# A change to a kernel

A Trainium2 kernel in raw Bass. Each change is traced through the code before it is run; then its result is given, and at the end why.

## The inputs

From the reference program:

~~~python
D_MODEL = 2048
BATCH = 1
SEQ = 256
DEPTH = 1
DEC_BATCH = 8
DEC_SEQ = 1
PAST_LEN = 2048
PAGE_SIZE = 128
N_HEADS = 8
HEAD_DIM = 64
V_DIM = 2 * HEAD_DIM
ATTN_QK_WIDTH = N_HEADS * 2 * HEAD_DIM
ATTN_V_WIDTH = N_HEADS * V_DIM
SSM_WIDTH = D_MODEL // 2
SSM_GROUP = 16
N_GROUPS = SSM_WIDTH // SSM_GROUP
STATE_DIM = 64
D_FF = 5504
CONV_W = 3
NUM_BUCKETS = 32
MAX_EXACT = NUM_BUCKETS // 2
MAX_DISTANCE = 128
Q_BLOCK = 128
LN_EPS = 1e-5
NEG_INF = -1e30
Q_END = ATTN_QK_WIDTH
K_END = 2 * ATTN_QK_WIDTH
V_END = K_END + ATTN_V_WIDTH
U_END = V_END + SSM_WIDTH
GA_END = U_END + D_MODEL
IN_WIDTH = GA_END + D_MODEL
kernel_name = 'diffattn_s5_gated_convffn_deepnorm_step'
~~~

The reference program's inputs, by name, type and shape:

~~~text
x_prompt: float32 [1, 256, 2048]
x_sample: float32 [8, 1, 2048]
cache_k: float32 [1, 160, 128, 8, 2, 64]
cache_v: float32 [1, 160, 128, 8, 128]
state_ssm_re: float32 [1, 8, 64, 64]
state_ssm_im: float32 [1, 8, 64, 64]
state_conv: float32 [1, 8, 2, 11008]
page_table: int32 [8, 16]
rel_bias: float32 [32, 8]
w_in: float32 [1, 2048, 8192]
lambda_q1: float32 [1, 64]
lambda_k1: float32 [1, 64]
lambda_q2: float32 [1, 64]
lambda_k2: float32 [1, 64]
subln_g: float32 [1, 128]
ssm_a_re: float32 [1, 64, 64]
ssm_a_im: float32 [1, 64, 64]
ssm_log_dt: float32 [1, 64]
ssm_b_re: float32 [1, 64, 64, 16]
ssm_b_im: float32 [1, 64, 64, 16]
ssm_c_re: float32 [1, 64, 16, 64]
ssm_c_im: float32 [1, 64, 16, 64]
ssm_d: float32 [1, 1024]
w_glu: float32 [1, 1024, 1024]
w_proj_attn: float32 [1, 1024, 2048]
w_proj_ssm: float32 [1, 1024, 2048]
w_out: float32 [1, 2048, 2048]
ln1_g: float32 [1, 2048]
ln1_b: float32 [1, 2048]
w_up: float32 [1, 2048, 11008]
conv_w: float32 [1, 3, 11008]
conv_b: float32 [1, 11008]
w_down: float32 [1, 5504, 2048]
ln2_g: float32 [1, 2048]
ln2_b: float32 [1, 2048]
~~~

## The kernel

This version passes the check below. Parts that the changes do not touch are left out, as marked.

~~~python
from contextlib import ExitStack
import numpy as np
import concourse.bass as bass
from concourse import mybir
ALU = mybir.AluOpType
ACT = mybir.ActivationFunctionType
AX = mybir.AxisListType
F32 = mybir.dt.float32
I32 = mybir.dt.int32
F32R = mybir.dt.float32r
P = 128
D = 2048
T = 256
B = 8
N = T + B
H = 8
HD = 64
PAGES = 16
POOL_PAGES = 160
KW = H * 2 * HD
SW = 1024
G = 64
S = 64
C = 16
# ... lines 25 to 27 left out
KT = D // P
HT = SW // P
NB = 32
SLOTS = 4
K_PLACES = 5
# ... lines 33 to 64 left out
def wait(eng, sem, value):
    if isinstance(value, int) and value <= 0:
        return
    eng.wait_ge(sem, value)
# ... lines 69 to 75 left out
    def wait(self, n=None):
        wait(self.eng, self.sem, self.base + (self.n if n is None else n))
    def enter(self, i, first, per):
        self.outer, self.per = self.base + self.n, per
# ... lines 80 to 84 left out
def in_pairs(kind, first, end):
    return [((kind, i), (kind, i + 1)) for i in range(first, end, 2)]
# ... lines 87 to 94 left out
GROUPS += in_pairs("g", 28, 30) + in_pairs("glu", 0, HT) + in_pairs("g", 30, 32)
SLOT_ORDER = [what for group in GROUPS for what in group]
SLOT = {what: n for n, what in enumerate(SLOT_ORDER)}
CHUNKS, CHUNK, FREED_BY = [], {}, []
for _group in GROUPS:
    _k_tiles = HT if _group[0][0] == "glu" else KT
    _n_chunks = _k_tiles * len(_group) // KT
    for _c in range(_n_chunks):
        CHUNK[_group[0], _c] = len(CHUNKS)
# ... lines 104 to 109 stand in the diff
    MAIL_ORDER += [("v_rows", _i), ("max_rows", _i), ("max", _i), ("sums", _i)] + ([("combine", _i - 1)] if _i else [])
    MAIL_ORDER += [("p_diff", _i)] + ([("k_rows", _i + 1)] if _i + 1 < H else [])
MAIL_ORDER += [("attention", H - 1), ("kv_sample", 0), ("combine", H - 1), ("prompt_states", 0), ("sample_states", 0)]
MAIL = {what: n for n, what in enumerate(MAIL_ORDER)}
# ... lines 114 to 119 left out
SPLIT_UP, SPLIT_DOWN = OUT - PROJ0, UP - PROJ0
def build(nc, a, out, scratch):
    with ExitStack() as ctx:
# ... lines 123 to 128 left out
        ring = sb("weight_ring", SLOTS * KT * P)
# ... lines 130 to 138 left out
        page_no = sb("page_numbers", B * PAGES, I32, rows=1)
        def overlay(*parts):
            with ExitStack() as stage:
                placed = [stage.enter_context(nc.sbuf_tensor(name, [P, cols], F32)) for name, cols in parts]
            return [t for t, (name, _) in zip(placed, parts) if not name.startswith("skip")]
        GATES = 2 * KT * N
        s_lo, m_hi, m_lo, a_hi, w_hi, a_lo, w_lo, s_hi = overlay(
            ("skip_x_gates", KT * N + GATES), ("ssm_lo", HT * N), ("skip1", 704), ("merged_hi", KT * N),
            ("merged_lo", KT * N), ("att_hi", HT * N), ("skip2", 888), ("weights_hi", 2 * KT * P), ("skip3", 32),
            ("att_lo", HT * N), ("skip4", HT * N), ("weights_lo", 2 * KT * P), ("ssm_hi", HT * N))
        h_hi, hid_hi, hid_lo, h_lo, late = overlay(
            ("h_hi", KT * N), ("hidden_hi", FT * N), ("hidden_lo", FT * N), ("skip5", 4136), ("h_lo", KT * N),
            ("skip_weights_lo", 2 * KT * P), ("ffn_scratch", 2144))
# ... lines 152 to 161 stand in the diff
            def cut(cols):
                at[0] += cols
                assert at[0] <= end, (at[0], end)
                return tensor[:, at[0] - cols:at[0]]
            return cut
        xt = work[:, 0:KT * N]
        gate = work[:, 4224:12672]
        k_all = work[:, 12672:14784]
        glu = work[:, 12672:14784]
        big = work[:, 15488:26840]
        v_pages = work[:, 15488:19584]
        q_b = [work[:, 19712 + 1024 * i:20736 + 1024 * i] for i in range(2)]
        BIAS = 23936
        bias = [work[:, BIAS + 256 * j:BIAS + 256 * (j + 1)] for j in range(2)]
        k_more = work[:, BIAS + 512:BIAS + 1536]
        mats = work[:, 26936:31032]
        att = work[:, 31064:33176]
        yg = work[:, 33176:35288]
        k_pages = work[:, 35288:39384]
        cut = cutter(work, 14784, 15488)
        o_rows, times, q_rows, xf = cut(256), cut(T), cut(P), cut(2 * PAIRS)
        cut = cutter(work, 21760, 23936)
        score = [cut(288) for _ in range(2)] + [work[:, 12384:12672]]
        s_sb, ax0, sums, w_new = cut(768), cut(512), cut(256), cut(64)
        qk_new, qk_smp = work[:, 19584:19648], work[:, 19648:19712]
        cut = cutter(work, 26048, 26936)
        v_t, v_rows, k_rows = [cut(T), work[:, BIAS + 1536:BIAS + 1792]], cut(T), cut(T)
        cut = cutter(work, 39384, 41496)
        tab = [cut(768) for _ in range(2)]
        p_diff_t = cut(384)
        cut = cutter(work, 41496, 42000)
# ... lines 193 to 202 stand in the diff
        xs_new, u_mask, y_mask = work[:, 19712:20224], work[:, 20224:20480], work[:, 20480:20736]
        xf_rows, xs_rows, kvs_rows = work[:, 20736:20992], work[:, 20992:21504], work[:, 21504:21760]
        gelu_t = work[:, 26936:29048]
        sq_prompt = work[:, 23936:25984]
        state_rows, par_rows, ln_rows = (work[:, 35288:37336], work[:, 37336:37848], work[:, 37848:38360])
        sq_sample, root_sample = times[:, 0:64], times[:, 64:128]
        mask4, signs, bias_nw = small[:, 320:324], small[:, 352:368], small[:, 432:496]
        bank = [ctx.enter_context(nc.psum_tensor(f"bank{i}", [P, 512], F32)) for i in range(8)]
        def chunk_weight(g, k, m):
            first = g % SLOTS * KT * P + (k * len(CHUNKS[g][0]) + m) * P
            return ring[:, first:first + P]
        def slot3(j, k0, k1):
            return ring[:, (j * KT + k0) * P:(j * KT + k1) * P].rearrange("p (k m) -> p k m", m=P)
        def rounded(t, k, width=N):
            return t[:, k * width:(k + 1) * width].bitcast(F32R)
        def weight(t, m, k):
# ... lines 219 to 236 stand in the diff
            return ring4[:, n % 4 * KW:(n % 4 + 1) * KW]
        def key_page(n):
            j = n % K_PLACES
            return k_more if j == 4 else k_pages[:, j * KW:(j + 1) * KW]
# ... lines 241 to 247 left out
        u3 = yg.rearrange("p (t n) -> p t n", t=HT)
        MT = mats.rearrange("p (t c) -> p t c", t=HT)
        fcut = cutter(late, 0, 2144)
        acc = [fcut(N) for _ in range(4)]
        th = [fcut(N) for _ in range(2)]
        up10 = fcut(2 * 10 * UP_PAIRS)
        up_rows = fcut(P)[0:2 * 10 * UP_PAIRS]
        lcut = cutter(work, 23936, 26048)
# ... lines 256 to 267 left out
        Y_CHUNKS = [(0, 0, 2), (0, 1, 3), (0, 2, 4), (1, 0, 1), (0, 3, 0), (1, 1, 7), (2, None, 6), (1, 2, 2), (1, 3, 3)]
# ... lines 269 to 272 left out
        ring_in = sems(*(f"weights_in{j}" for j in range(SLOTS)))
        k_in = sems(*(f"k_in{j}" for j in range(K_PLACES)))
# ... lines 275 to 282 left out
        rel_ready, const_ready, mt_zero, bpad_zero, times_ready = sems(
            "rel_ready", "constants_ready", "matrices_zeroed", "b_padding_zeroed", "times_ready")
        xs_tr, xs_copied, first_w_in = sems("x_sample_transposed", "x_sample_copied", "first_weights_in")
        xh_ready, xl_ready, zh_ready, zh_used, zl_ready = sems(
# ... lines 287 to 290 left out
        s5_tr, s5_used, s5_act, s5_dve = sems("s5_transposed", "s5_copied", "s5_act_steps", "s5_dve_steps")
        lam_exp, acc_zero = sems("lambda_exp", "pv_sums_zeroed")
        pool_c, dve_c, act_c = sems("pool_chain", "dve_chain", "act_chain")
        slot_done, z_read, zv_read = sems("m_tiles_done", "m_tiles_read_by_act", "m_tiles_read_by_dve")
# ... lines 295 to 332 left out
        def load_weights(eng, g):
            group, c = CHUNKS[g]
            w, col = weights_of(group[0])
            width, rows, j = P * len(group), KT * P // len(group), g % SLOTS
            eng.dma_start(ring[:, j * KT * P:(j + 1) * KT * P].rearrange("p (k m) -> p k m", m=width),
                          w[c * rows:(c + 1) * rows, col:col + width].rearrange("(k p) m -> p k m", p=P)
                          ).then_inc(ring_in[j], 16)
        @block.sync
        def _(sp):
            def load_slot(n, j, *parts, split=False):
                if split:
                    sp.wait_ge(wl_ready, n - SLOTS - PROJ0 + 1)
                else:
                    sp.wait_ge(slot_done, FREED_BY[len(CHUNKS) - SLOTS + j] + 1)
                k0 = 0
                for w, rows, col in parts:
                    src = w[0:rows, bass.ds(col, P)].rearrange("(k p) m -> p k m", p=P)
                    sp.dma_start(slot3(j, k0, k0 + rows // P), src).then_inc(ring_in[j], 16)
# ... lines 351 to 357 left out
            first = CHUNKS[0][0]
# ... lines 359 to 398 left out
            sp.dma_start(bass.AP(scratch.tensor, TOEP_AT, [[384, H], [1, 384]]), toep_rows[0:H, :]).then_inc(toep_out, 16)
# ... lines 400 to 407 left out
            def load_page(cache, n, place, arrived):
                at = sp.value_load(page_no[0:1, n:n + 1], min_val=0, max_val=POOL_PAGES - 1)
                sp.dma_start(place, cache[bass.ds(at, 1)].rearrange("o p k -> (o p) k")).then_inc(arrived, 16)
            def load_keys(b, p):
                n = PAGES * b + p
                wait(sp, k_free, 2 * (n - K_PLACES) + 2)
                load_page(ck, n, key_page(n), k_in[n % K_PLACES])
# ... lines 415 to 421 left out
            def store_rows(h, name, rows, stored):
                sp.wait_ge(mail_read, MAIL[name[0] + "_rows", h] + 1)
                sp.dma_start(out[name].rearrange("(c p) k -> p c k", p=P)[:, :, h * P:(h + 1) * P],
# ... lines 425 to 431 stand in the diff
            sp.dma_start(bass.AP(scratch.tensor, 0, [[P, H], [KW, B], [1, P]]), q_rows[0:64, :]).then_inc(q_out, 16)
            sp.wait_ge(q_out, 16)
            load_query(0)
# ... lines 435 to 444 stand in the diff
                             "N0", "N1", "V13", "N2", "N3", "N4"):
                    kind, p = what[0], int(what[1:]) if what[1:].isdigit() else 0
                    if kind == "K":
                        load_keys(i + 1, p)
                    elif kind == "N" and i + 2 < B:
                        load_keys(i + 2, p)
                    elif kind == "V" and (i or p > 3):
                        load_values(i, p)
                    elif kind == "P" and i:
                        load_values(i - 1, p)
                    elif kind == "Q" and i + 2 < B:
                        load_query(i + 2)
                    elif what == "Bias":
                        load_bias(i + 1)
                    elif what == "Sk":
                        store_rows(i, "k_prompt", k_rows, k_stored)
                    elif what == "Sv":
# ... lines 462 to 523 left out
            def load_down(i, o):
                k0, k1 = DOWN_PARTS[o % 3]
                j = (UP + o) % SLOTS
                sp.wait_ge(wl_ready, i * 12 + SPLIT_DOWN + o - SLOTS + 1)
                src = w_down[k0 * P:k1 * P, bass.ds(i * 4 * P + o // 3 * P, P)].rearrange("(k p) m -> p k m", p=P)
                sp.dma_start(slot3(j, 0, k1 - k0), src).then_inc(ring_in[j], 16)
# ... lines 530 to 538 left out
            for first, name in ((0, "ln2_g"), (32, "ln2_g"), (64, "ln2_b"), (96, "ln2_b")):
                for dst, c0 in ((late_par[first:first + 2, 0:1536], 0), (work[first:first + 2, 41216:41728], 1536)):
                    cols = dst.shape[1]
                    sp.dma_start(dst, a[name][:, c0:c0 + cols].to_broadcast([2, cols])).then_inc(rows_in2, 16)
# ... lines 543 to 559 left out
        def _(pool):
# ... lines 561 to 573 left out
            pool.memset(b_pad[:, :], 0.0).then_inc(bpad_zero, 1)
            pool.memset(MT[:, :, 256:512], 0.0).then_inc(mt_zero, 1)
            def fractions(n):
                turns, whole_turns, part = (tab[n % 2][:, k * 256:(k + 1) * 256] for k in range(3))
                pool.wait_ge(tv_ready, n + 1)
                ch.did(pool.tensor_scalar(whole_turns, turns, 1.5 * 2 ** 23, -1.5 * 2 ** 23, ALU.add, ALU.add))
                ch.wait()
                pool.tensor_tensor(part, turns, whole_turns, ALU.subtract).then_inc(tf_ready, 1)
            def products(b, p):
# ... lines 583 to 585 left out
                pool.wait_ge(k_in[n % K_PLACES], 16 * (n // K_PLACES + 1))
# ... lines 587 to 589 left out
            fractions(0)
            fractions(1)
            for p in range(PAGES):
                if p == 1:
# ... lines 594 to 602 stand in the diff
                        fractions(4 * i + 6)
                    if p == 5:
                        fractions(4 * i + 7)
                    if p == 11 and i + 2 < HT:
                        fractions(4 * i + 8)
                    if p == 14 and i + 2 < HT:
                        fractions(4 * i + 9)
# ... lines 610 to 614 left out
            def divide(k):
                if k == 0:
                    pool.wait_ge(first_centred, 1)
                elif k >= 4:
                    ch.wait(centred[k])
                pool.tensor_tensor(xtile(k), xtile(k), std_sb[0], ALU.mult).then_inc(norm_ready, 1)
            def h_low(k):
                pool.wait_ge(hn_ready, k + 1)
                cols = slice(k * N, (k + 1) * N)
                pool.tensor_tensor(h_lo[:, cols].bitcast(F32R), h_tmp[k % 4], h_hi[:, cols], ALU.subtract).then_inc(h_ready, 1)
# ... lines 625 to 640 left out
            pool.memset(work[:, 41216:41728], 0.0).then_inc(rows_zero, 1)
# ... lines 642 to 654 left out
        def _(pe):
# ... lines 656 to 663 left out
            def x_columns(j):
                pe.wait_ge(x_piece[j], 16)
                for k in range(4 * j, 4 * j + 4):
                    at = bank[(2, 3, 6, 7)[k % 4]]
# ... lines 668 to 690 left out
            def z_group(group, at={}):
                n, tiles = SLOT[group[0]], y_tiles if group[0][0] == "glu" else x_tiles
                per, step, done = KT // len(group), len(tiles) // 4, 0
                for c in range(len(tiles) // per):
                    g = CHUNK[group[0], c]
                    pe.wait_ge(ring_in[g % SLOTS], 16 * (g // SLOTS + 1))
                    for m in range(len(group)):
                        if c == 0:
                            wait(pe, z_read, n + m - 1)
                        for k in range(c * per, (c + 1) * per):
                            last = pe.matmul(bank[(n + m) % 2][:, 0:N], chunk_weight(g, k - c * per, m), tiles[k],
                                             start=(k == 0), stop=(k == len(tiles) - 1))
                            if k == len(tiles) - 1:
                                last.then_inc(slot_done, 1)
                            done += 1
                            if done % step == 0 and done // step in at:
                                at[done // step]()
            def z_groups(groups, at={}):
                first = 0
# ... lines 710 to 712 left out
            def z_tile(*group):
                z_group(group)
            def split_group(group, at={}):
                n, step = SLOT[group[0]], 0
                for c in range(2):
                    g = CHUNK[group[0], c]
                    pe.wait_ge(zh_ready, g - 1)
                    for m in range(2):
                        if c == 0:
                            wait(pe, z_read, n + m - 1)
                        for k in range(8):
                            w, dst = w_rounded(g)[:, k, m * P:(m + 1) * P].bitcast(F32R), bank[(n + m) % 2][:, 0:N]
                            pe.matmul(dst, w, x_rounded(8 * c + k), start=(c == 0 and k == 0), stop=False)
                            last = pe.matmul(dst, w, x_rest(8 * c + k), start=False, stop=False)
                        if m == 1:
                            last.then_inc(zh_used, 1)
                        step += 1
                        if step in at:
                            at[step]()
                    pe.wait_ge(zl_ready, g - 1)
                    for m in range(2):
                        for k in range(8):
                            last = pe.matmul(bank[(n + m) % 2][:, 0:N], w_rest(g)[:, k, m * P:(m + 1) * P].bitcast(F32R),
# ... lines 736 to 741 stand in the diff
            posted = [0]
            def post(what):
                assert MAIL[what] == posted[0], what
                wait(pe, mail_read, posted[0])
                posted[0] += 1
            def first_products(m, k0, k1):
                for k in range(k0, k1):
                    last = pe.matmul(bank[m][:, 0:N], chunk_weight(k // 8, k % 8, m), x_tiles[k], start=(k == 0), stop=(k == KT - 1))
                if k1 == KT:
                    last.then_inc(slot_done, 1)
# ... lines 752 to 763 left out
            pe.wait_ge(ring_in[0], 16)
# ... lines 765 to 768 left out
            pe.wait_ge(ring_in[1], 16)
# ... lines 770 to 787 left out
            def c_columns(k):
# ... lines 789 to 791 left out
                for t in range(2):
                    for r in range(2):
                        at = r * 1024 + (2 * k + t) * P
                        last = transpose(bank[4 + k][:, (2 * t + r) * P:(2 * t + r + 1) * P], c_rows[:, at:at + P])
                last.then_inc(s5_tr, 1)
            def scan_rows():
                pe.wait_ge(s5_dve, 3)
                pe.wait_ge(s5_used, 1)
# ... lines 800 to 805 left out
            def first_states():
                pe.wait_ge(s5_used, 2)
# ... lines 808 to 811 left out
            def b_columns(k):
                pe.wait_ge(s5_dve, 4)
                pe.wait_ge(s5_used, 3 + k)
                for t in range(2):
                    for r in range(2):
                        at = r * 1024 + (2 * k + t) * P
# ... lines 818 to 820 left out
            def bu(t, p):
                n = 4 * t + p
                if p == 0:
                    pe.wait_ge(s5_used, 10)
                    pe.wait_ge(z_read, SLOT["u", t] + 1)
# ... lines 826 to 831 left out
            def cx(t, p):
# ... lines 833 to 836 left out
                for r in range(2):
                    at = (2 + r) * P + 32 * p
# ... lines 839 to 841 left out
            def scores(h, blk, j):
# ... lines 843 to 845 left out
                elif blk:
                    pe.wait_ge(z_read, SLOT["k", h] + 1)
# ... lines 848 to 859 left out
            def values_to_rows(h):
                post(("v_rows", h))
                pe.wait_ge(z_read, SLOT["v", h] + 1)
# ... lines 863 to 898 left out
                        {2: first_states, 5: lambda: b_columns(0), 6: lambda: b_columns(1), 7: lambda: b_columns(2),
                         8: lambda: b_columns(3)})
            def query_rows():
# ... lines 902 to 908 stand in the diff
            bu(0, 2)
# ... lines 910 to 917 stand in the diff
                for j in range(2):
# ... lines 919 to 925 stand in the diff
                    pe.wait_ge(um_ready, 1)
                    pe.wait_ge(sc_read, 2 * (H - 1))
                for t in range(t0, t0 + 2):
# ... lines 929 to 942 left out
            def outputs_and_inputs(t, first):
                cx(t, first)
# ... lines 945 to 955 left out
            for i in range(H - 1):
                t, whole = i + 1, i + 2 < HT
# ... lines 958 to 962 left out
                at = {2: lambda: (values_to_rows(i), pages_pv(i - 1, 12, 13)),
# ... lines 964 to 1007 left out
            pe.wait_ge(xs_ready, 4 * HT)
# ... lines 1009 to 1045 left out
            def products(m, off, sums, width=N, between=None):
# ... lines 1047 to 1061 left out
                last.then_inc(slot_done, 1)
# ... lines 1063 to 1065 left out
            pe.wait_ge(z_read, PROJ0 - 1)
# ... lines 1067 to 1069 left out
            def proj(i):
                for j in range(4):
                    if j == 1:
                        pe.wait_ge(z_read, PROJ0)
# ... lines 1074 to 1170 left out
        def _(act):
            ch = Chain(act, act_c)
            def copy(dst, src, scale=1.0):
                return act.activation(dst, src, ACT.Copy, scale=scale)
            def row(k):
                return s5_rows[0:PAIRS, k * P:(k + 1) * P]
            for k in range(1, KT, 2):
                act.wait_ge(tr, k + 1)
                copy(xtile(k)[:, 0:T], bank[(2, 3, 6, 7)[k % 4]][:, 0:T]).then_inc(x_act, 1)
            def round_weights(g):
                act.wait_ge(ring_in[g % SLOTS], 16 * (g // SLOTS + 1))
# ... lines 1182 to 1187 stand in the diff
            act.wait_ge(xs_copied, 1)
            act.wait_ge(x_dve, KT // 2)
            act.wait_ge(x_act, KT // 2)
            for k in range(KT):
                copy(x_rounded(k), xtile(k)).then_inc(xh_ready, 1)
            round_weights(2)
            def evict(what):
                kind, i = what
                n = SLOT[what]
                src = bank[n % 2][:, 0:N]
                act.wait_ge(slot_done, n + 1)
                if kind == "q":
                    copy(head_of(att, i), src).then_inc(z_read, 1)
                elif kind == "k":
                    copy(head_of(k_all, i), src).then_inc(z_read, 1)
                elif kind == "u":
                    copy(head_of(yg, i), src).then_inc(z_read, 1)
                elif kind == "v":
                    wait(act, mail, MAIL["v_rows", i - 2] + 1 if i > 1 else 0)
                    copy(v_smp[:, 8 * i:8 * i + 8], src[:, T:N])
                    copy(v_t[i % 2], src[:, 0:T]).then_inc(z_read, 1)
                elif kind == "g":
                    act.activation(gate[:, i * N:(i + 1) * N], src, ACT.Tanh, scale=0.5).then_inc(z_read, 1)
                else:
                    act.activation(glu[:, i * N:(i + 1) * N], src, ACT.Tanh, scale=0.25).then_inc(z_read, 1)
                if n in FREES and FREES[n] + SLOTS < len(CHUNKS):
                    load_weights(act, FREES[n] + SLOTS)
# ... lines 1215 to 1219 left out
                act.wait_ge(mail, taken[0] + 1)
                taken[0] += 1
            def setup_copy(n, dst, src):
                act.wait_ge(tr, KT + n + 1)
                copy(dst, src).then_inc(tr_used, 1)
            def turns(n):
                act.wait_ge(s5_used, 5)
                act.wait_ge(times_ready, 1)
                wait(act, xs_ready, n - 1)
                act.activation(tab[n % 2][:, 0:256], times, ACT.Identity, scale=scan_par[:, PAIRS + n:PAIRS + n + 1]
                               ).then_inc(tv_ready, 1)
            def rotation(n):
                cos, neg_sin, sin = (tab[n % 2][:, k * 256:(k + 1) * 256] for k in range(3))
                act.wait_ge(tf_ready, n + 1)
                ch.did(act.activation(cos, sin, ACT.Abs))
                ch.did(act.activation(neg_sin, sin, ACT.Sin, scale=-TWO_PI_DOWN))
                ch.wait()
                act.activation(cos, cos, ACT.Sin, scale=-TWO_PI_DOWN, bias=small[:, 4:5])
                act.activation(sin, sin, ACT.Sin, scale=TWO_PI_DOWN).then_inc(tab_ready, 1)
            def final_states(n):
                act.wait_ge(xs_ready, n + 1)
                copy(xf.rearrange("p (r q) -> p r q", r=2)[:, :, n],
                     x_st[n % 2].rearrange("p (r n) -> p r n", r=2)[:, :, T - 1]).then_inc(xf_read, 1)
            def exps(h, blk):
                act.wait_ge(sc_read, 2 * h + (1 if blk else 2))
                first, width = (0, T) if blk else (512, P)
                for j in range(2):
                    k = 2 * (1 - blk) + j
                    cols = s_sb[:, first + j * width:first + (j + 1) * width]
# ... lines 1249 to 1254 left out
            def key_rows(h):
                take(("k_rows", h))
                wait(act, k_stored, 16 * h)
                copy(k_rows, bank[2][:, 0:T]).then_inc(mail_read, 1)
            def value_rows(h):
                take(("v_rows", h))
                wait(act, v_stored, 16 * h)
                copy(v_rows, bank[2][:, 0:T]).then_inc(mail_read, 1)
            def p_diff_copy(h):
                take(("p_diff", h))
                copy(p_diff_t, bank[2][:, 0:384]).then_inc(mail_read, 1)
            def attention(h):
                take(("attention", h))
                copy(head_of(att, h, T), bank[2][:, 0:T]).then_inc(mail_read, 1)
            def sums_copy(b):
                take(("sums", b))
                copy(sums[:, 32 * b:32 * b + 32], bank[2][:, 0:32]).then_inc(mail_read, 1)
# ... lines 1272 to 1275 left out
            def copy_sums(b):
                act.wait_ge(v_used, PAGES * (b + 1))
                wait(act, mail, MAIL["combine", b - 1] + 1 if b else 0)
                copy(o_rows, bank[5][:, 0:2 * P]).then_inc(o_copied, 1)
# ... lines 1280 to 1287 left out
            setup_copy(0, toep_rows[0:H, :], bank[4][0:H, 0:384])
            act.wait_ge(tr, KT + 2)
            for first, end in ((0, PAGES - 1), (PAGES - 1, PAGES)):
                far = bank[5][:, (first > 0) * H:(first > 0) * H + H]
                last = copy(bias_pg[:, first * 16:end * 16].rearrange("p (g h j) -> p g h j", h=H, j=2),
                            far.unsqueeze(1).unsqueeze(3).to_broadcast([P, end - first, H, 2]))
# ... lines 1294 to 1296 left out
            evict(("q", 2))
            evict(("q", 3))
            round_weights(5)
            round_weights(6)
            evict(("q", 4))
            evict(("q", 5))
            round_weights(7)
# ... lines 1304 to 1309 stand in the diff
            copy(qk_smp.rearrange("p (h b) -> p h b", h=H), att3[:, :, T:N]).then_inc(smp_ready, 1)
            turns(0)
            turns(1)
            take(("q_rows", 0))
            copy(q_rows[0:64, :], bank[2][0:64, 0:P], HD ** -0.5).then_inc(mail_read, 1)
            rotation(0)
            evict(("u", 0))
            rotation(1)
            final_states(0)
            turns(2)
            evict(("k", 0))
            final_states(1)
            turns(3)
            rotation(2)
            evict(("k", 1))
            rotation(3)
            final_states(2)
            turns(4)
            evict(("k", 2))
# ... lines 1329 to 1343 stand in the diff
                            bank[2 + 2 * j][:, 0:64].rearrange("p (h b) -> p h b", h=H), HD ** -0.5)
            last.then_inc(mail_read, 1)
            evict(("v", 0))
            key_rows(0)
            for i in range(H - 1):
                t, whole = i + 1, i + 2 < HT
                tiles = [what for group in ROUNDS[i] for what in group]
# ... lines 1351 to 1355 left out
                rotation(4 * t + 2)
                if not whole:
                    evict(tiles[0])
                turns(4 * t + 3)
                final_states(4 * t + 1)
                if whole:
                    evict(tiles[0])
# ... lines 1363 to 1393 left out
            act.wait_ge(y_ready, HT)
            act.wait_ge(ys_ready, 1)
            act.wait_ge(cs_done, HT // 2)
# ... lines 1397 to 1429 left out
            copy(conv_state[:, 30 * FT:32 * FT], bank[3][:, 8 * FT + 4 * KT:10 * FT + 4 * KT]).then_inc(late_read, 1)
            take(("kv_sample", 0))
            copy(kvs_rows[0:64, :], bank[2][0:64, 0:T]).then_inc(mail_read, 1)
            combined(B - 1)
            take(("prompt_states", 0))
            copy(xf_rows[0:PAIRS, :], bank[2][0:PAIRS, 0:2 * P]).then_inc(mail_read, 1)
            take(("sample_states", 0))
            copy(xs_rows, bank[2][:, :]).then_inc(mail_read, 1)
            def high(g, off, branch=False, k_tiles=KT):
                g, j = g + off // SLOTS, off % SLOTS
                base = 16 * (len(CHUNKS) // SLOTS)
                act.wait_ge(ring_in[j], (g + 1) * 32 + base if branch else (g + 1) * 16 + base + 16 * 4)
# ... lines 1442 to 1461 left out
            def deviation(ln):
# ... lines 1463 to 1465 left out
                if ln:
                    scaled_y(KT - 1)
                    copy(stats[0:64].bitcast(F32R), bank[7][0:64, 0:N], -1.0).then_inc(stats_hi, 1)
                else:
                    copy(mean_y[ln], bank[7][:, 0:N], -1.0).then_inc(mean_copied, 1)
# ... lines 1471 to 1498 left out
            def up_rows_copy(i, pairs):
                act.wait_ge(upt_done, i + 1)
                wait(act, upr_stored, 64 * i)
                copy(up_rows[0:20 * pairs], bank[4][0:20 * pairs, 0:P]).then_inc(upt_read, 1)
            first_tails = up10.rearrange("p (v r q) -> p v r q", v=2, q=UP_PAIRS)
            for t in range(2 * UP_PAIRS):
# ... lines 1505 to 1508 left out
                act.wait_ge(slot_done, OUT + t + 1)
                copy(w_cols[v], bank[t % 4][:, N:NW]).then_inc(wc_ready, 1)
# ... lines 1511 to 1517 left out
                copy(first_tails[:, v, :, q], bank[t % 4][:, T - 2:N]).then_inc(tap0, 1)
# ... lines 1519 to 1523 left out
            def up(i, pairs):
                tails = up10[:, 0:20 * pairs].rearrange("p (v r q) -> p v r q", v=2, q=pairs)
                for q in range(pairs):
                    wait(act, hid_ready, UP_PAIRS * i + q - 1)
                    for v in range(2):
# ... lines 1529 to 1531 left out
                        act.wait_ge(slot_done, OUT + 12 * i + t + 1)
# ... lines 1533 to 1535 left out
                        copy(tails[:, v, :, q], bank[t % 4][:, T - 2:N]).then_inc(tap0, 1)
# ... lines 1537 to 1544 left out
            first = SPLIT_DOWN // 4
# ... lines 1546 to 1574 left out
            copy(stats[64:P].bitcast(F32R), std_sb[1][64:P]).then_inc(stats_hi, 1)
            act.wait_ge(rstd_ready, 2)
            for n in range(0, len(Y_CHUNKS), 2):
                c, _, b = Y_CHUNKS[n]
# ... lines 1579 to 1583 left out
        def _(dve):
# ... lines 1585 to 1598 left out
                if k == 2:
                    dve.wait_ge(xs_tr, 1)
                    dve.tensor_copy(x3[:, :, T:N], bank[4][:, 0:P].rearrange("p (k b) -> p k b", b=B)).then_inc(xs_copied, 1)
            def rest_of_weights(g):
# ... lines 1603 to 1608 stand in the diff
                dve.tensor_tensor(x_rest(k), xtile(k), x_rounded(k).bitcast(F32), ALU.subtract).then_inc(xl_ready, 1)
            rest_of_weights(2)
            dve.wait_ge(rows_in, 48)
            dve.wait_ge(s5_act, 1)
# ... lines 1613 to 1619 left out
            link(dve.tensor_copy(whole[0:PAIRS], t_im))
            link(dve.tensor_copy(tmp, whole[0:PAIRS]))
            link(dve.tensor_tensor(turns, t_im, tmp, ALU.subtract))
# ... lines 1623 to 1646 left out
            for k in range(4):
                dve.wait_ge(s5_tr, 1 + k)
                src = bank[4 + k][:, :].rearrange("p (t r q g c) -> p t r q g c", t=2, r=2, q=4, g=2)
                dst = MT[:, 2 * k:2 * k + 2, 256:512].rearrange("p t (r q g c) -> p t r q g c", r=2, q=4, g=2)
# ... lines 1651 to 1656 left out
                last.then_inc(s5_used, 1)
# ... lines 1658 to 1660 left out
            dve.tensor_copy(scan_par[:, :], bank[4][:, 0:7 * PAIRS]).then_inc(s5_used, 1)
            rest_of_weights(6)
            dve.wait_ge(s5_used, 5)
# ... lines 1664 to 1667 left out
            for r, ((x, y), op) in enumerate((((fr, fi), ALU.subtract), ((fi, fr), ALU.add))):
                ch.did(dve.tensor_tensor(w0, b_re, x, ALU.mult))
                link(dve.tensor_tensor(w1, b_im, y, ALU.mult))
                for g in range(2):
                    rows = slice(64 * g, 64 * g + 64)
                    dst = b_pad[rows, r * 1024:(r + 1) * 1024].rearrange("p (q c) -> p q c", c=2 * C)[:, :, g * C:(g + 1) * C]
                    last = dve.tensor_tensor(dst, w0[rows], w1[rows], op)
# ... lines 1675 to 1681 left out
            dve.tensor_copy(x0[:, :], bank[5][:, :]).then_inc(s5_used, 1)
            dve.wait_ge(lam_in, 6 * 16)
            lam = small[:, 64:64 + 4 * HD].rearrange("p (m k d) -> p m k d", m=2, k=2)
            prod = lam_prod.rearrange("p (m d) -> p m d", m=2)
            link(dve.tensor_tensor(prod, lam[:, :, 0, :], lam[:, :, 1, :], ALU.mult))
            dve.tensor_reduce(small[:, 26:28], prod, AX.X, ALU.add).then_inc(s5_dve, 2)
            for k in range(4):
# ... lines 1689 to 1694 stand in the diff
            dve.wait_ge(lam_exp, 1)
            link(dve.tensor_tensor(small[:, 25:26], small[:, 29:30], small[:, 28:29], ALU.subtract))
            link(dve.tensor_scalar(small[:, 25:26], small[:, 25:26], -LAM_INIT, None, ALU.add))
            ch.did(dve.tensor_scalar(small[:, 30:31], small[:, 24:25], 1.0 - LAM_INIT, None, ALU.mult))
# ... lines 1699 to 1703 left out
            x0r, x0i = (x0[:, r * 256:(r + 1) * 256].rearrange("p (b q) -> p b q", b=B) for r in range(2))
            xar, xai = (ax0[:, r * 256:(r + 1) * 256].rearrange("p (b q) -> p b q", b=B) for r in range(2))
            xtr, xti = (ax_tmp[:, r * 256:(r + 1) * 256].rearrange("p (b q) -> p b q", b=B) for r in range(2))
# ... lines 1707 to 1739 left out
            def maxima(h, blk):
# ... lines 1741 to 1744 left out
                first, width = (0, T) if blk else (512, P)
# ... lines 1746 to 1792 left out
            def shift(b):
                dve.wait_ge(mail, MAIL["max", b] + 1)
                s3 = score[b % 3][:, 0:272].rearrange("p (g c) -> p g c", c=16)
                dve.tensor_tensor(s3, s3, bank[2][:, 0:16].unsqueeze(1).to_broadcast([P, PAGES + 1, 16]),
                                  ALU.subtract).then_inc(mail_read, 1)
# ... lines 1798 to 1808 left out
            def reduce_pages(b, *pages):
                if b < B:
                    for p in pages:
                        reduce_page(b, p)
            states(0, 0)
            states(0, 1)
            reduce_pages(0, 0, 1)
            states(0, 2, lambda: reduce_page(0, 2))
            reduce_pages(0, 3, 4)
# ... lines 1818 to 1827 stand in the diff
            for i in range(H - 1):
                t, b = i + 1, i + 1
                page_max(i)
# ... lines 1831 to 1836 left out
                if i == H - 2:
                    u_new = u3[:, :, T:N].unsqueeze(2).to_broadcast([P, HT, 4, B])
                    mask = mask4.unsqueeze(1).unsqueeze(3).to_broadcast([P, HT, 4, B])
                    dve.wait_ge(z_read, SLOT["u", HT - 1] + 1)
                    dve.tensor_tensor(u_mask.rearrange("p (t q b) -> p t q b", t=HT, q=4), u_new, mask, ALU.mult
# ... lines 1842 to 1853 left out
                if i == H - 2:
                    dve.wait_ge(bs_done, HT // 2)
# ... lines 1856 to 1860 left out
                if i == H - 2:
                    reduce_pages(b, 12, 13)
                    dve.wait_ge(cs_done, HT // 2)
# ... lines 1864 to 1898 left out
            dve.wait_ge(z_read, SLOT["v", H - 1] + 1)
# ... lines 1900 to 1913 left out
            dve.wait_ge(z_read, SLOT["glu", HT - 1] + 1)
# ... lines 1915 to 1917 left out
            dve.tensor_tensor(s_lo[:, :].bitcast(F32R), glu, s_hi[:, :], ALU.subtract).then_inc(ssm_ready, 1)
# ... lines 1919 to 1924 left out
            def low(m, off, k_tiles=KT):
                dve.wait_ge(wh_ready, m + 1)
                dve.wait_ge(slot_done, PROJ0 + m - 1)
                cols = slice((off % 2) * KT * P, (off % 2) * KT * P + k_tiles * P)
                dve.tensor_tensor(w_lo[:, cols].bitcast(F32R), slot3(off % SLOTS, 0, k_tiles).rearrange("p k m -> p (k m)"),
                                  w_hi[:, cols], ALU.subtract).then_inc(wl_ready, 1)
            def merge(i):
                for j in range(4):
# ... lines 1933 to 1936 left out
                    dve.wait_ge(slot_done, PROJ0 + n + 1)
# ... lines 1938 to 1947 left out
                    dve.tensor_tensor(m_lo[:, bass.ds(n * N, N)].bitcast(F32R), one, m_hi[:, bass.ds(n * N, N)],
                                      ALU.subtract).then_inc(merged_ready, 1)
# ... lines 1950 to 1959 left out
            def low_sum(n):
                dve.wait_ge(gh_ready, n + 1)
                dve.scalar_tensor_tensor(gy_lo[:, n * NW:n * NW + N].bitcast(F32R), xtile(n), ln_par[:, n:n + 1],
                                         gy_hi[:, n * NW:n * NW + N], ALU.mult, ALU.subtract).then_inc(gy_ready, 1)
            def add_tile(ln, n, count):
# ... lines 1965 to 1982 left out
                dve.wait_ge(slot_done, count)
                dve.tensor_tensor(tile, tile, bank[n % 2][:, 0:N], ALU.add).then_inc(zv_read, 1)
                dve.wait_ge(zv_read, LN_BASE[ln] + n + 1)
                if n == 1:
                    dve.wait_ge(first_mean, ln + 1)
                    for k in range(2):
                        dve.tensor_tensor(xtile(k), xtile(k), c, ALU.subtract).then_inc(shifted, 1)
# ... lines 1990 to 1995 left out
            def deviation(ln):
                dve.wait_ge(var_done, ln + 1)
                dve.wait_ge(msq_ready, ln + 1)
                dve.tensor_tensor(std_sb[ln], bank[5][:, 0:N], mean_sq[ln], ALU.subtract).then_inc(var_ready, 1)
                if not ln:
                    dve.wait_ge(mean_copied, 1)
                    first = x3[:, 0:4, :]
# ... lines 2003 to 2013 left out
            dve.tensor_tensor(gy_cols[1].bitcast(F32R), ln1, gy_cols[0], ALU.subtract).then_inc(gy_ready, 1)
# ... lines 2015 to 2083 left out
            dve.tensor_tensor(stats[96:P].bitcast(F32R), std_sb[1][96:P], stats[96:P], ALU.subtract).then_inc(stats_ready, 1)
# ... lines 2085 to 2089 left out
            for n in range(1, len(Y_CHUNKS), 2):
                c, _, b = Y_CHUNKS[n]
# ... lines 2092 to 2118 left out
    for name, shape, _ in _OUTS:
# ... lines 2120 to 2124 left out
~~~

## The check

Each version is built for the chip and then run in the instruction-level simulator with its race detector on. The run must end, and the outputs must be finite and agree with the reference within bounds. A version can fail by a data race, a semaphore race, a deadlock, NaN or inf, wrong values, a read of memory that it has not written, or a refusal by the build. The simulator fills memory that was never written with NaN and refuses most reads of bytes that still belong to an earlier tile.

## Change 1, to the kernel above

~~~diff
--- before.py
+++ after.py
@@ -104,6 +104,9 @@
         FREED_BY.append(SLOT[_group[_c - _n_chunks]])
         CHUNKS.append((_group, _c))
 FREES = {n: g for g, n in enumerate(FREED_BY)}
+LATE_GROUPS = [(("u", 0),), (("k", 6), ("k", 7)), (("u", 1),), (("v", 0),)]
+EARLY = CHUNK[("u", 0), 0] - CHUNK[("q", 2), 0]
+LATE = [g for g, (group, _) in enumerate(CHUNKS) if group in LATE_GROUPS]
 MAIL_ORDER = [("q_rows", 0), ("new_scores", 0), ("k_rows", 0)]
 for _i in range(H):
     MAIL_ORDER += [("attention", _i - 1)] if _i else []
@@ -152,10 +155,9 @@
         NW = N + 2
         gy_hi, gy_lo = overlay(("skip_x_and_hidden", KT * N + 6 * N), ("scaled_sums_hi", KT * NW), ("scaled_sums_lo", KT * NW))
         norm_rows, norm_stats = overlay(("skip_to_h_lo", 31064), ("norm_rows", D), ("skip6", 13 * N - D), ("norm_stats", 2 * N))
-        xq_hi_0, wq_hi, wq_lo_0, xq_lo_0, wq_lo_1, xq_lo_1, xq_hi_1 = overlay(
-            ("skip_to_k", 12672), ("xq_hi_0", HT * N), ("skip7", 704), ("wq_hi", 2 * KT * P), ("wq_lo_0", KT * P), ("skip8", 128),
-            ("xq_lo_0", HT * N), ("skip9", 3064), ("wq_lo_1", 2 * KT * P), ("skip10", 5920), ("xq_lo_1", HT * N),
-            ("skip11", 320), ("xq_hi_1", HT * N))
+        xq_hi, xq_lo, wq_hi, wq_lo_0, wq_lo_1 = overlay(
+            ("skip_x", KT * N), ("xq_hi", KT * N), ("xq_lo", KT * N), ("skip7", 2816), ("wq_hi", 2 * KT * P),
+            ("wq_lo_0", KT * P), ("skip8", 5304), ("wq_lo_1", 2 * KT * P))
         work = sb("work", 42000)
         def cutter(tensor, start, end):
             at = [start]
@@ -193,10 +195,10 @@
         bias_pg, new_sc, v_smp = cut(256), cut(P), cut(64)
         cut = cutter(late_par, 0, 1784)
         rot, x_st, scan_par = cut(512), [cut(512) for _ in range(2)], cut(7 * PAIRS)
-        cut = cutter(work, 4224, 12672)
-        c_rows, b_work, b_pad, x0_rows, toep_rows, x0, lam_prod, whole, ax_tmp = (
-            cut(2 * HT * P), cut(2048), cut(2048), cut(512), cut(384), cut(512), cut(P), cut(P), cut(512))
-        whole = whole.bitcast(I32)
+        c_rows, b_work, b_pad = work[:, 36952:39000], work[:, 12672:14720], work[:, 39384:41432]
+        cut = cutter(work, 22048, 23936)
+        x0, ax_tmp, _, x0_rows, lam_prod, whole = cut(512), cut(512), cut(32), cut(512), cut(P), cut(P)
+        toep_rows, whole = k_more[:, 0:384], whole.bitcast(I32)
         s5_rows = yg
         x_rows = work[:, 15488:15488 + 3 * D].rearrange("p (c d) -> p c d", c=3)
         table = k_pages[0:NB + 1, 0:OH_COLS]
@@ -219,18 +221,24 @@
             return rounded(t, (m % 2) * KT + k, P)
         def xtile(k):
             return xt[:, k * N:(k + 1) * N]
-        def x_half(halves, k):
-            return halves[k // HT][:, k % HT * N:(k % HT + 1) * N].bitcast(F32R)
         def x_rounded(k):
-            return x_half((xq_hi_0, xq_hi_1), k)
+            return xq_hi[:, k * N:(k + 1) * N].bitcast(F32R)
         def x_rest(k):
-            return x_half((xq_lo_0, xq_lo_1), k)
+            return xq_lo[:, k * N:(k + 1) * N].bitcast(F32R)
         def w_rounded(g):
             return wq_hi[:, g % 2 * KT * P:(g % 2 + 1) * KT * P].rearrange("p (k m) -> p k m", m=2 * P)
         def w_rest(g):
             if g % 2 == 0:
                 return wq_lo_1[:, :].rearrange("p (k m) -> p k m", m=4 * P)[:, :, 0:2 * P]
             return wq_lo_0[:, :].rearrange("p (k m) -> p k m", m=2 * P)
+        def half_chunk(tensor, first, part):
+            return tensor[:, first + part * KT * P // 2:first + (part + 1) * KT * P // 2]
+        def late_hi(part):
+            return half_chunk(wq_hi, 0, part)
+        def late_lo(part):
+            return half_chunk(wq_hi, KT * P, part)
+        def ring_half(e, part):
+            return half_chunk(ring, LATE[e] % SLOTS * KT * P, part)
         def ring_chunk(g):
             return ring[:, g % SLOTS * KT * P:(g % SLOTS + 1) * KT * P].rearrange("p (k m) -> p k m", m=2 * P)
         def page(ring4, n):
@@ -425,7 +433,7 @@
                              rows.rearrange("p (c d) -> p c d", c=2)).then_inc(stored, 16)
             sp.wait_ge(page_in, 16)
             sp.wait_ge(tr_used, 3)
-            sp.wait_ge(slot_done, H)
+            sp.wait_ge(s5_used, 4)
             for p in range(K_PLACES):
                 load_keys(0, p)
             sp.wait_ge(mail_read, MAIL["q_rows", 0] + 1)
@@ -435,10 +443,11 @@
             load_query(1)
             for p in range(K_PLACES, PAGES):
                 load_keys(0, p)
+            for p in range(K_PLACES):
+                load_keys(1, p)
+            sp.wait_ge(slot_done, SLOT["v", 0] + 1)
             for p in range(4):
                 load_values(0, p)
-            for p in range(K_PLACES):
-                load_keys(1, p)
             for i in range(H - 1):
                 for what in ("Sk", "P14", "P15", "V0", "K5", "V1", "K6", "Sv", "V2", "K7", "V3", "Bias", "K8", "Q", "V4", "K9",
                              "V5", "K10", "V6", "K11", "V7", "V8", "K12", "V9", "K13", "V10", "K14", "V11", "K15", "V12",
@@ -594,9 +603,11 @@
                     fractions(2)
                 if p == 3:
                     fractions(3)
+                if p == 9:
+                    fractions(4)
+                if p == 11:
+                    fractions(5)
                 products(0, p)
-            fractions(4)
-            fractions(5)
             for i in range(H):
                 for p in range(PAGES if i + 1 < B else 0):
                     if p == 3:
@@ -736,6 +747,41 @@
                                              x_rounded(8 * c + k), start=False, stop=(c == 1 and k == 7))
                         if c == 1:
                             last.then_inc(slot_done, 1)
+                        step += 1
+                        if step in at:
+                            at[step]()
+            def late_group(group, at={}):
+                n, step = SLOT[group[0]], 0
+                per = KT // len(group)
+                for c in range(len(group)):
+                    e = LATE.index(CHUNK[group[0], c])
+                    final = c == len(group) - 1
+                    for part in range(2):
+                        pe.wait_ge(zh_ready, EARLY + 2 * e + part + 1)
+                        w = late_hi(part).rearrange("p (k m) -> p k m", k=per // 2)
+                        for m in range(len(group)):
+                            dst = bank[(n + m) % 2][:, 0:N]
+                            if c == 0 and part == 0:
+                                wait(pe, z_read, n + m - 1)
+                            for k in range(per // 2):
+                                x = c * per + part * per // 2 + k
+                                rounded_w = w[:, k, m * P:(m + 1) * P].bitcast(F32R)
+                                pe.matmul(dst, rounded_w, x_rounded(x), start=x == 0, stop=False)
+                                last = pe.matmul(dst, rounded_w, x_rest(x), start=False, stop=False)
+                        last.then_inc(zh_used, 1)
+                        step += 1
+                        if step in at:
+                            at[step]()
+                    for part in range(2):
+                        pe.wait_ge(zl_ready, EARLY + 2 * e + part + 1)
+                        w = late_lo(part).rearrange("p (k m) -> p k m", k=per // 2)
+                        for m in range(len(group)):
+                            for k in range(per // 2):
+                                x = c * per + part * per // 2 + k
+                                last = pe.matmul(bank[(n + m) % 2][:, 0:N], w[:, k, m * P:(m + 1) * P].bitcast(F32R),
+                                                 x_rounded(x), start=False, stop=x == KT - 1)
+                            if final and part:
+                                last.then_inc(slot_done, 1)
                         step += 1
                         if step in at:
                             at[step]()
@@ -902,7 +948,7 @@
                 post(("q_rows", 0))
                 pe.wait_ge(smp_ready, 1)
                 transpose(bank[2][0:64, 0:P], qk_smp).then_inc(mail, 1)
-            z_group((("u", 0),), {1: query_rows})
+            late_group((("u", 0),), {1: query_rows})
             z_group((("k", 0), ("k", 1)), {1: lambda: (bu(0, 0), bu(0, 1))})
             cx(0, 0)
             cx(0, 1)
@@ -910,8 +956,8 @@
             bu(0, 3)
             z_tile(("k", 2), ("k", 3))
             z_group((("k", 4), ("k", 5)), {4: lambda: (cx(0, 2), cx(0, 3))})
-            z_tile(("k", 6), ("k", 7))
-            z_tile(("u", 1))
+            late_group((("k", 6), ("k", 7)))
+            late_group((("u", 1),))
             def new_scores():
                 post(("new_scores", 0))
                 pe.wait_ge(qk_ready, 1)
@@ -919,7 +965,7 @@
                     rows = slice(64 * j, 64 * j + 64)
                     last = pe.matmul(bank[2 + 2 * j][:, 0:64], ones[rows, :], qk_new[rows, :], start=True, stop=True)
                 last.then_inc(mail, 1)
-            z_group((("v", 0),), {2: new_scores})
+            late_group((("v", 0),), {2: new_scores})
             keys_to_rows(0)
             def sample_bu(t0):
                 if t0 == 0:
@@ -1182,6 +1228,12 @@
                 wait(act, zh_used, g - 3)
                 wait(act, zl_ready, g - 3)
                 copy(w_rounded(g).bitcast(F32R), ring_chunk(g)).then_inc(zh_ready, 1)
+            def round_late(e):
+                act.wait_ge(ring_in[LATE[e] % SLOTS], 16 * (LATE[e] // SLOTS + 1))
+                for part in range(2):
+                    act.wait_ge(zh_used, EARLY + 2 * e + part - 1)
+                    act.wait_ge(zl_ready, EARLY + 2 * e + part - 1)
+                    copy(late_hi(part).bitcast(F32R), ring_half(e, part)).then_inc(zh_ready, 1)
             act.wait_ge(rows_in, 48)
             act.wait_ge(const_ready, 7)
             act.activation(small[0:PAIRS, 2:4], small[0:PAIRS, 0:2], ACT.Exp).then_inc(s5_act, 1)
@@ -1304,6 +1356,7 @@
             act.wait_ge(lam_in, 6 * 16)
             act.wait_ge(s5_dve, 6)
             act.activation(small[:, 28:30], small[:, 26:28], ACT.Exp).then_inc(lam_exp, 1)
+            round_late(0)
             evict(("q", 6))
             evict(("q", 7))
             act.wait_ge(z_read, SLOT["q", H - 1] + 1)
@@ -1329,15 +1382,19 @@
             evict(("k", 3))
             final_states(3)
             turns(5)
+            round_late(1)
             evict(("k", 4))
             evict(("k", 5))
+            round_late(2)
             evict(("k", 6))
-            rotation(4)
             evict(("k", 7))
+            round_late(3)
             act.wait_ge(z_read, SLOT["k", H - 1] + 1)
             copy(qk_smp.rearrange("p (h b) -> p h b", h=H), k_all3[:, :, T:N]).then_inc(smp_ready, 1)
+            rotation(4)
+            round_late(4)
+            evict(("u", 1))
             rotation(5)
-            evict(("u", 1))
             take(("new_scores", 0))
             for j in range(2):
                 last = copy(new_sc.rearrange("p (b h j) -> p j h b", h=H, j=2)[:, j],
@@ -1603,6 +1660,17 @@
                 dve.wait_ge(zh_ready, g - 1)
                 wait(dve, zh_used, g - 2 if g > 3 else 0)
                 dve.tensor_tensor(w_rest(g).bitcast(F32R), ring_chunk(g), w_rounded(g), ALU.subtract).then_inc(zl_ready, 1)
+            def rest_of_late(e):
+                for part in range(2):
+                    dve.wait_ge(zh_ready, EARLY + 2 * e + part + 1)
+                    if e == 0:
+                        dve.wait_ge(zh_used, 6)
+                    elif e == 2:
+                        dve.wait_ge(zh_used, EARLY + 2 * e + 1)
+                    else:
+                        dve.wait_ge(slot_done, {1: SLOT["u", 0], 3: SLOT["k", H - 1], 4: SLOT["u", 1]}[e] + 1)
+                    dve.tensor_tensor(late_lo(part).bitcast(F32R), ring_half(e, part), late_hi(part), ALU.subtract
+                                      ).then_inc(zl_ready, 1)
             dve.wait_ge(times_ready, 1)
             for k in range(KT):
                 dve.wait_ge(xh_ready, k + 1)
@@ -1689,6 +1757,7 @@
                 dve.wait_ge(s5_tr, 7 + k)
                 dve.tensor_copy(MT[:, 2 * k:2 * k + 2, 0:256],
                                 bank[4 + (6 + k) % 4][:, :].rearrange("p (t c) -> p t c", t=2)).then_inc(s5_used, 1)
+            rest_of_late(0)
             dve.wait_ge(s5_used, 10)
             dve.wait_ge(s5_tr, 10)
             dve.memset(bank[5][:, 0:2 * P], 0.0).then_inc(acc_zero, 1)
@@ -1818,10 +1887,17 @@
             states(0, 3, lambda: reduce_page(0, 5))
             reduce_pages(0, 6, 7, 8, 9)
             y_out(0)
-            reduce_pages(0, 10, 11, 12, 13, 14, 15)
+            rest_of_late(1)
+            reduce_pages(0, 10)
+            rest_of_late(2)
+            reduce_pages(0, 11)
+            rest_of_late(3)
             dve.wait_ge(z_read, SLOT["k", H - 1] + 1)
             dve.tensor_tensor(qk_new.rearrange("p (h b) -> p h b", h=H), att3[:, :, T:N], k_all3[:, :, T:N],
                               ALU.mult).then_inc(qk_ready, 1)
+            reduce_pages(0, 12)
+            rest_of_late(4)
+            reduce_pages(0, 13, 14, 15)
             dve.wait_ge(mail_read, MAIL["new_scores", 0] + 1)
             sc2 = new_sc.rearrange("p (x j) -> p x j", j=2)
             link(dve.tensor_tensor(sc2, sc2, bias_nw.unsqueeze(2).to_broadcast([P, B * H, 2]), ALU.add))
~~~

### Trace

1. Hunks, in order.
 - Constants: `LATE_GROUPS`, `EARLY`, `LATE` list the chunks of u0, k6/k7, u1 and v0.
 - Overlay: `xq_hi`, `xq_lo`, `wq_hi`, `wq_lo_0`, `wq_lo_1` are placed anew.
 - Cuts: `c_rows`, `b_work`, `b_pad`, `x0`, `ax_tmp`, `x0_rows`, `lam_prod`, `whole`, `toep_rows` move.
 - Helpers: `x_rounded`, `x_rest`, `late_hi`, `late_lo`, `ring_half`.
 - SP: the key loads wait `s5_used` 4 instead of `slot_done` H. `load_keys(1, ...)` moves ahead, and the first value loads wait `slot_done` of v0.
 - Pool: `fractions(4)` and `fractions(5)` move to p = 9 and 11.
 - PE: `late_group` replaces four plain groups; it touches banks 0/1, `zh_used` and `slot_done`.
 - ACT: `round_late(0..4)` is added and `rotation(4)` moves.
 - DVE: `rest_of_late(0..4)` is added, 1 to 4 of them among page reductions.

2. Overlay addresses, with KT*N = 4224. `xq_hi` is 4224..8448 and `xq_lo` is 8448..12672. After 2816, `wq_hi` is 15488..19584 and `wq_lo_0` is 19584..21632. After 5304, `wq_lo_1` is 26936..31032. The last three are where they were. `gate` (4224..12672) shares bytes with the x halves. Does a "g" eviction overwrite x too early? An eviction waits `slot_done` of its own g tile, and PE completes matmuls in order. The printed PE code runs the v0 late group, the last reader of the halves, before the rounds. That closes on `act.wait_ge(slot_done, n + 1)`.

3. Chunk numbers. q0/q1 use chunks 0 and 1, and `split_group` takes 2 to 7 for q2..q7, by `zh_ready, g - 1` and `round_weights(2)` to `(7)`. u0 is chunk 8 and `EARLY` = 6. `LATE` holds five chunks: u0, two for k6/k7, u1 and v0.

4. Semaphore counts of the late path.
 - e = 0: ACT waits `zh_used` 5 then 6, and posts `zh_ready` 7 and 8. DVE waits `zh_ready` 7 and 8 and `zh_used` 6, and posts `zl_ready` 7 and 8. PE waits 7 and 8 on each.
 - e = 2: ACT waits 9 then 10. `zh_used` 9 and 10 come from e = 1's high products, which need no eviction beyond k4 and k5, both placed earlier on ACT.
 - e = 4: ACT waits 13 then 14, which e = 3 supplies; PE runs u1 after `evict(("k", 7))` is possible.
 DVE for e = 2 waits `zh_used` EARLY+5 = 11. Does it protect `late_lo` from e = 1's low products? `zh_used` 11 is posted by part 0 of e = 2, after those products in PE order, and PE completes in order. ACT needs only 10 for part 1 of e = 2, so no cycle forms.

5. Could the moved Pool work hang? `fractions(4)` needs `tv_ready` 5 from `turns(4)`, and `fractions(5)` needs 6 from `turns(5)`. Both stand on ACT before `round_late(1)`. DVE reaches `reduce_pages(0, 10)` after `rest_of_late(1)`, whose `zh_ready` ACT posts without needing page 10. No cycle appears.

6. New constants' places. `b_work` 12672..14720 lies on `k_all`; its readers finish before DVE posts `s5_dve`, and ACT has waited `s5_dve` 6 before `evict(("k", 0))`. `x0_rows` 23104..23616 equals `ax0`; `x0` 22048..22560 lies over `score[1]` and `s_sb`, which are for later work. `c_rows` 36952..39000 lies in key places 1 to 3; the new `sp.wait_ge(s5_used, 4)` covers four `c_columns` transposes, whose results DVE copied. `toep_rows` sits in `k_more`; the lines after its store are left out, so the order against `load_keys(0, 4)` is not settled.

7. `b_pad` = `work[:, 39384:41432]`. The cutter at 39384 gives `tab[0]` = 39384..40152, `tab[1]` = 40152..40920 and `p_diff_t` = 40920..41304. Previously `b_pad` lay in 8320..10368, away from both tables. Who still reads `b_pad` when the tables are first written?
 Reads: `b_columns(k)` takes columns `r * 1024 + (2 * k + t) * P`. For k = 3, r = 0 that is 768..1024, so work 40152..40408. For r = 1 it is 41176..41432.
 Writes: `turns(1)` writes `tab[1][:, 0:256]`, which is 40152..40408. This is an exact overlap with `b_columns(3)`.

8. Which group carries `b_columns(3)`? The call's head is left out, but the dictionary reads `5: b_columns(0)` to `8: b_columns(3)`. `b_columns(0)` waits `s5_dve` 4, posted after DVE fills `b_pad`, which follows `rest_of_weights(6)`. That waits `zh_used` g-2 = 4, which chunk 5 posts at step 6 of the q4/q5 group. Hanging `b_columns(0)` at step 5 of that group would block itself. The next statement on PE after the `query_rows` definition is the u0 group, so the carrier is q6/q7.
 Steps in `split_group`: each c takes two high and two low steps, so c = 1 has 5, 6, 7 and 8. Step 8 is counted after the low products of m = 1, hence after `last.then_inc(slot_done, 1)` for q7. `b_columns(3)` therefore follows that increment.

9. What orders ACT's `turns(1)` after it? ACT runs `round_late(0)` (`zh_used` 6 and `zl_ready` 6 at most), `evict(("q", 6))`, `evict(("q", 7))`, a `z_read` wait, the `qk_smp` copy, `turns(0)`, `turns(1)`. The q7 eviction waits the increment that precedes `b_columns(3)`. `turns` waits `s5_used` 5, `times_ready` 1 and, for n = 1, `xs_ready` 0, which is nothing. The DVE copy of `b_columns(3)` is `s5_used` 10, and `b_columns(3)` itself may start only at `s5_used` 6. So `s5_used` 5 proves nothing about it.
 The earlier `s5_dve` 6 comes from the `lam_prod` reduction, which does not depend on the transposes. No printed wait gives the order.

10. Do the other overlaps close? `turns(0)` writes 39384..39640, the part `b_columns(0)` reads at step 5; PE completes in order and q7's increment follows. Pool's `tab[1]` thirds, 40408..40920, are `b_pad` 1024..1536, read by `b_columns(0)` and `(1)`, also finished. Only `b_columns(3)` is exposed.

11. Weighing. The late-weight handshake balances. The one fault found is ACT's write of 40152..40408 against the PE read of the same SBUF bytes, with no semaphore between them. The Trainium skill's architecture page says engines run in parallel unless a semaphore orders them, and calls such access a hazard. The forecast is a data race on `b_pad` against `tab[1]`; the residual doubt is in left-out lines.

Verdict before the run: it fails with a data race (chance of passing: 12 in 100).

### Result

The version failed with a data race.

~~~text
RaceCondition: Single-core race (core 0)
WRITE(work) without proper synchronization with prior op READ(work) which is PE instruction #416, but this WRITE is only synchronized with PE instructions through #415.
Prior Instruction I-5571 :  PE Matmult wait:S[s5_copied]>=6 out=[dt.float32@bank5_set:[[512, 128], [1, 128]]] in=[dt.float32@ident_set:[[128, 128], [1, 128]], dt.float32@work_set+40152:[[42000, 128], [1, 128]]] start_tensor_calc=True stop_tensor_calc=True is_transpose=True tile_size=(128, 128) tile_position=(0, 0) 
Current Instruction I-13240 : ACT Activation wait:S[times_ready]>=1 out=[dt.float32@work_set+40152:[[42000, 128], [1, 256]]] in=[dt.float32@work_set+15040:[[42000, 128], [1, 256]], 0, dt.float32@conv_and_ln_parameters_set+1569:[[1784, 128], [1, 1]], 0] func=ActivationFunctionType.Identity  update:S[turns_ready]++1
~~~

## Trying a fix

Steps 7 to 9 found this: ACT I-13240 is `turns(1)` writing work 40152, and PE #416 (I-5571, `s5_copied` 6) is `b_columns(3)` reading it. The moved `b_pad` needs `turns` to wait for `s5_used` 10, DVE's copy of that transpose.

~~~diff
--- before.py
+++ after.py
@@ -1276,5 +1276,5 @@
                 copy(dst, src).then_inc(tr_used, 1)
             def turns(n):
-                act.wait_ge(s5_used, 5)
+                act.wait_ge(s5_used, 10)
                 act.wait_ge(times_ready, 1)
                 wait(act, xs_ready, n - 1)
~~~

Count 10 follows DVE's wait for `s5_tr` 10, so all `b_pad` transposes precede the first table write, and Pool's writes follow through `tv_ready`. The new wait could deadlock only if DVE needed `turns` first, but its four copies stand before `rest_of_late(0)` and depend on the q6/q7 group. The larger risk is a second overlap among the moved buffers, whose uses are partly left out. Chance of passing: 77 in 100.

The patched version passed the check.

The passing run confirms that the `s5_used` 10 wait removes the race and brings no deadlock; the patched version was not run on a chip. The patch cures the fault and keeps the whole change. It orders more than the race needs: `turns(0)`, whose bytes were already ordered, now waits too, and for DVE's copy as well as PE's read. A wait in `turns(1)` for `s5_tr` 10 would be the narrower place, untested.

## Why change 1 failed

The deciding rule is in the architecture page of the Trainium skill: engines run in parallel unless a semaphore orders them. In the kernel before the change `b_pad` lay at 8320..10368, clear of `tab`, so a wait for 5, which covers the copy of `scan_par`, was enough. On a chip the write could land before the transpose reads `b_pad`, giving wrong B columns (not run).

The trace in hindsight. Steps 7 to 9 decided the case, and they hold: the overlap, the place of `b_columns(3)` after the q7 increment, and the wait that stops short of it. Step 8 inferred the carrier group from a call whose head is left out, and the message agrees with it. Step 6 left `toep_rows` against `load_keys(0, 4)` open; the patched version adds no order there and passes, so the check found no fault in it.

To carry over. When a scratch buffer moves onto bytes that another engine writes later, find its last reader and check that the writer's waits place the write after that reader's completion, directly or through a later step such as DVE's copy here; a wait chosen for another operand, such as `s5_used` 5 here, may stop short of it.
